# A change to a kernel

A Trainium2 kernel in raw Bass. Each change is traced through the code before it is run; then its result is given, and at the end why.

## The inputs

From the reference program:

~~~python
D_MODEL = 1024
BATCH = 1
SEQ = 2048
DEPTH = 2
GRID_W = 64
CTX_LEN = 256
N_MIXERS = 2
N_A = (DEPTH + 1) // 2
N_B = DEPTH // 2
N_HEADS = 8
NOPE_DIM = 128
ROPE_DIM = 64
V_DIM = 128
Q_LORA = 384
KV_LORA = 256
ATTN_W = N_HEADS * V_DIM
MLA_IN = Q_LORA + KV_LORA + ROPE_DIM + ATTN_W
ROPE_BASE = 10000.0
Q_BLOCK = 128
CONV_W = D_MODEL
CONV_K = 31
CONV_PAD = CONV_K // 2
EPS = 1e-6
kernel_name = "hybrid_mla_conformer_prefix_dit"
_drawn_inputs = setup_inputs
def setup_inputs(seed: int = 0) -> dict:
    key = jax.random.key(seed)
    ks = iter(jax.random.split(key, 32))
    f32 = jnp.float32
    def nrm(shape, scale):
        return jax.random.normal(next(ks), shape, f32) * scale
    d = D_MODEL
    return {
        "x": nrm((BATCH, SEQ, d), 1.0),
        "c": nrm((BATCH, d), 1.0),
        "ctx": nrm((BATCH, CTX_LEN, d), 1.0),
        "c_ctx": nrm((d,), 1.0),
        "w_mod": nrm((DEPTH, d, 3 * d), 0.3 * d ** -0.5),
        "b_mod": nrm((DEPTH, 3 * d), 0.01),
        "g_pre": 1.0 + nrm((DEPTH, d), 0.02),
        "g_post": 1.0 + nrm((DEPTH, d), 0.02),
        "mla_w_in": nrm((N_A, d, MLA_IN), d ** -0.5),
        "mla_g_q": 1.0 + nrm((N_A, Q_LORA), 0.02),
        "mla_w_uq": nrm((N_A, Q_LORA, N_HEADS * (NOPE_DIM + ROPE_DIM)), Q_LORA ** -0.5),
        "mla_g_kv": 1.0 + nrm((N_A, KV_LORA), 0.02),
        "mla_w_ukv": nrm((N_A, KV_LORA, N_HEADS * (NOPE_DIM + V_DIM)), KV_LORA ** -0.5),
        "mla_w_o": nrm((N_A, ATTN_W, d), ATTN_W ** -0.5),
        "cv_w_in": nrm((N_B, d, 3 * CONV_W), d ** -0.5),
        "cv_w_dw": nrm((N_B, CONV_K, 1, CONV_W), CONV_K ** -0.5),
        "cv_b_dw": nrm((N_B, CONV_W), 0.01),
        "cv_g_ln": 1.0 + nrm((N_B, CONV_W), 0.02),
        "cv_b_ln": nrm((N_B, CONV_W), 0.01),
        "cv_w_o": nrm((N_B, CONV_W, d), CONV_W ** -0.5),
    }
def setup_inputs(seed=0):
    import zlib
    import numpy as np
    out = dict(_drawn_inputs(seed))
    spreads = {}
    factors = {'ctx': 5.01,
     'c_ctx': 3.106,
     'b_mod': 3.262,
     'g_pre': 8.0,
     'g_post': 8.0,
     'mla_g_q': 8.0,
     'mla_g_kv': 8.0,
     'cv_b_dw': 46.778,
     'cv_g_ln': 35.909,
     'cv_b_ln': 64.0}
    for name, (base, spread) in spreads.items():
        noise = np.random.default_rng([zlib.crc32(name.encode()), seed]).standard_normal(out[name].shape)
        drawn = base * np.exp(spread * noise) if base else spread * noise
        out[name] = __import__('jax').numpy.asarray(drawn.astype(out[name].dtype))
    for name, factor in factors.items():
        out[name] = (out[name] * factor).astype(out[name].dtype)
    return out
~~~

## The kernel

This version passes the check below. Parts that the changes do not touch are left out, as marked.

~~~python
import itertools
from contextlib import ExitStack
import numpy as np
import concourse.bass as bass
from concourse import mybir
F32 = mybir.dt.float32
F32R = mybir.dt.float32r
ALU = mybir.AluOpType
ACT = mybir.ActivationFunctionType
AXX = mybir.AxisListType.X
P = 128
D = 1024
KD = D // P
SEQ, CTX = 2048, 256
TOK = SEQ + CTX
BLK = 512
NBLK = SEQ // BLK
HEADS, NOPE, ROPE, VDIM = 8, 128, 64, 128
QL, KVL = 384, 256
KQ, KKV = QL // P, KVL // P
CONV_K, PAD = 31, 15
PHASES = 8
CCH = P // PHASES
NCOL = SEQ // PHASES
# ... lines 25 to 29 left out
NCHUNK = 5
# ... lines 31 to 35 left out
class Chain:
    def __init__(self, eng, sem, base=0):
        self.eng, self.sem, self.base, self.n = eng, sem, base, 0
    def __call__(self, ins):
        self.n += 1
        ins.then_inc(self.sem, 1)
        self.eng.wait_ge(self.sem, self.base + self.n)
class Net:
    def __init__(self, nc, stack):
        self.nc, self.stack = nc, stack
    def sem(self, name):
        return self.nc.alloc_semaphore(name=name)
    def sems(self, name, n):
# ... lines 49 to 54 stand in the diff
TURN_AT = ((2, 8, 9), (4, 9, 10), (6, 7, 9))
# ... lines 56 to 64 left out
def placed(nc, name, shape, dtype, at):
    with ExitStack() as st:
        if at:
            st.enter_context(nc.sbuf_tensor("to_" + name, [P, at // 4], F32))
        return st.enter_context(nc.sbuf_tensor(name, shape, dtype))
def load_first(nc, net, sp, pieces):
    for x in pieces:
        if x < 2 * NCHUNK:
            dst, src, sem = ((net.kr_raw, net.kr, net.s_krin), (net.k_raw, net.kn[0], net.s_k1))[x // NCHUNK]
# ... lines 74 to 79 left out
def first_high(nc, net, act, step):
    if step == 0:
        act.wait_ge(net.s_krin, 16 * NCHUNK)
        nc.scalar.activation(net.krhi[:], net.kr_raw[:], ACT.Copy).then_inc(net.s_krhi, 1)
    if step == 1:
        act.wait_ge(net.s_k1, 16 * NCHUNK)
        for c in range(NCHUNK):
            nc.scalar.activation(net.khi[:, chunk(c)], net.k_raw[:, chunk(c)], ACT.Copy).then_inc(net.s_khi, 1)
    if step == 2:
        act.wait_ge(net.s_q[0], 48)
        nc.scalar.activation(net.qhi[:, 0], net.qst[:, 0], ACT.Copy).then_inc(net.s_qhi, 1)
        nc.scalar.activation(net.qr_hl[:, 0], net.qrst[:, 0], ACT.Copy).then_inc(net.s_qhi, 1)
def first_low(nc, net, dve, step):
    if step == 0:
        dve.wait_ge(net.s_krhi, 1)
        nc.vector.tensor_tensor(net.krlo[:], net.kr_raw[:], net.krhi[:].bitcast(F32), ALU.subtract).then_inc(net.s_kr, 1)
    if step == 1:
        for c in range(NCHUNK):
            dve.wait_ge(net.s_khi, c + 1)
            nc.vector.tensor_tensor(net.klo[:, chunk(c)], net.k_raw[:, chunk(c)], net.khi[:, chunk(c)].bitcast(F32),
                                    ALU.subtract).then_inc(net.s_klo, 1)
    if step == 2:
        dve.wait_ge(net.s_qhi, 2)
        nc.vector.tensor_tensor(net.qlo[:, 0], net.qst[:, 0], net.qhi[:, 0].bitcast(F32), ALU.subtract)
        nc.vector.tensor_tensor(net.qr_hl[ROPE:P, 0], net.qrst[ROPE:P, 0], net.qr_hl[ROPE:P, 0].bitcast(F32),
                                ALU.subtract).then_inc(net.s_qlo, 1)
# ... lines 106 to 111 left out
def heads_low(nc, net, dve, p):
    dve.wait_ge(net.s_ohi, p + 1)
    nc.vector.tensor_tensor(net.o_lo[:, p % 2], net.o_raw[:, p % 2], net.o_hi[:, p % 2].bitcast(F32),
                            ALU.subtract).then_inc(net.s_olo, 1)
def w_o0_high(nc, net, act, k):
    act.wait_ge(net.s_w0[k], 16)
    nc.scalar.activation(net.w0hi[:, k], net.w0raw[:, k], ACT.Copy).then_inc(net.s_w0hi, 1)
def w_o0_low(nc, net, dve, k):
# ... lines 120 to 125 stand in the diff
    nc.tensor.matmul(out, whi, xhi, start=first, stop=False)
    nc.tensor.matmul(out, whi, xlo, start=False, stop=False)
    return nc.tensor.matmul(out, wlo, xhi, start=False, stop=last)
# ... lines 129 to 153 left out
def front(nc, net):
# ... lines 155 to 163 left out
        kind, i = name[0], int(name[1])
# ... lines 165 to 167 left out
        if kind in "RG":
# ... lines 169 to 190 left out
    with nc.cleanup_on_exit(), ExitStack() as st:
# ... lines 192 to 195 left out
        whi, wlo = sb("whi", [P, 3, D], F32R), sb("wlo", [P, 3, D], F32R)
# ... lines 197 to 205 left out
        raw = lat[:, 0:6 * BLK].rearrange("p (m n) -> p m n", m=6)
        xn = lat[:, 6 * BLK:11 * BLK].rearrange("p (m n) -> p m n", m=5)
# ... lines 208 to 219 left out
        msum = sb("msum", [P, MOD_FIRST, 2])
# ... lines 221 to 227 stand in the diff
        s_st, s_rst = net.s_st, net.sems("fr_rstored", 2)
        s_c, s_again = net.sems("fr_c_in", 2), net.sems("fr_mod_again", 2)
        (s_small, s_gains, s_csilu, s_mdot, s_mod, s_amul, s_add, s_whi, s_wlo, s_ss, s_rt, s_rx, s_slice, s_h,
         s_hhi, s_hlo, s_out, s_eva, s_evd, s_sq, s_ssum, s_sum, s_root, s_rinv, s_xn, s_xhi, s_xlo, s_cs, s_rob,
         s_rope, s_kr, s_krot, s_const, s_xr, s_rxst, s_rxin, s_xsq, s_xadd, s_xroot, s_xinv) = (net.sem("fr_" + n) for n in (
# ... lines 233 to 236 left out
        mod, amul, cc = net.mod, net.amul, net.cc
        block = st.enter_context(nc.Block())
# ... lines 239 to 493 left out
            def w_high(g):
                n = width_of(seq[g][1])
                act.wait_ge(s_w[g % 3], 16 * (g // 3 + 1))
                if 3 <= g < KD + 2:
                    act.wait_ge(s_slice, g - 2)
                elif g >= 3:
                    act.wait_ge(s_out, first_out[g - 2])
                nc.scalar.activation(whi[:, g % 3, 0:n], w_slot(g)[:, 0:n], ACT.Copy).then_inc(s_whi, 1)
# ... lines 502 to 662 left out
            def w_low(g):
                n = width_of(seq[g][1])
                dve.wait_ge(s_whi, g + 1)
                nc.vector.tensor_tensor(wlo[:, g % 3, 0:n], w_slot(g)[:, 0:n], whi[:, g % 3, 0:n].bitcast(F32),
                                        ALU.subtract).then_inc(s_wlo, 1)
# ... lines 668 to 811 left out
def attention(nc, net):
# ... lines 813 to 819 left out
    WO = 256
    TB = WO // P
    NT = SEQ // P
    RB = BLK // P
    WO_HIGH, WO_LOW, POOL_LOW = 7, 2, 2
    with nc.cleanup_on_exit(), ExitStack() as st:
        to = lambda n, s, at: placed(nc, "ao_" + n, s, F32, at)
        whi, wlo, ohi, olo = net.w0hi, net.w0lo, net.o_hi, net.o_lo
        hb, x1b = to("hb", [P, 4, BLK], 49152), to("ob", [P, 2, D], 57344)
        gpd, ytmp = to("gp", [P, D], 65536), to("tmp", [P, D], 69632)
        xt, junk = to("x", [P, 4, D], 73728), to("junk", [P, D], 124928)
        ss, rr, sx, rx = (to(n, [P, NT], 90112 + 4 * NT * i) for i, n in enumerate(("ss", "rr", "sx", "rx")))
        xn = to("xn", [P, 2 * RB, D], 161792)
        hlast = net.h1raw[:, HOMES[NBLK - 1]]
# ... lines 834 to 850 left out
        og = sb("og", [P, 2, BLK])
# ... lines 852 to 858 stand in the diff
        MCOL = TOK - (NCHUNK - 1) * BLK
# ... lines 860 to 862 left out
        s_g = net.sems("at_g_in", 2)
# ... lines 864 to 876 left out
        s_x, s_st, s_hst = net.sems("ao_x_in", 4), net.sems("ao_stored", 2), net.sems("ao_h_stored", 4)
        s_wlo, s_olo, s_wlo_first, s_olo_first = net.s_w0lo, net.s_olo, net.sem("w_o0_low_first"), net.sem("og_low_first")
        (s_gpd, s_y, s_ss, s_rt, s_rs, s_tmp, s_x1, s_sx, s_rtx, s_rx, s_xn, s_To, s_hid,
# ... lines 880 to 885 stand in the diff
        def index(h, j):
            return h * NBH + j
# ... lines 888 to 891 left out
        def tail(i):
# ... lines 893 to 900 stand in the diff
            return (t, range(2 * i, 2 * i + 2)) if 0 <= t < LB and i < KD // 2 else (t, range(0))
        def width(t):
            return BLK if t < LB else BLK - P
# ... lines 904 to 942 left out
        def _(sp):
# ... lines 944 to 1008 left out
            for n in range(NT):
                if n % TB == 0 and n and n // TB + 1 < NT // TB:
                    p = n // TB + 1
                    sp.wait_ge(s_y, n)
# ... lines 1013 to 1021 stand in the diff
                        store_h(t, k)
                sp.wait_ge(s_x1, n + 1)
                sp.dma_start(net.x1[n * P:(n + 1) * P, :], x1b[:, n % 2]).then_inc(s_st[n % 2], 16)
                if n + 4 < NT:
# ... lines 1026 to 1031 left out
        def _(pe):
# ... lines 1033 to 1124 left out
            def turn(t, k):
# ... lines 1126 to 1131 left out
                for r in range(width(t) // P):
                    mm = nc.tensor.transpose(To[:, n % 2, r * P:(r + 1) * P],
                                             xn[:, t % 2 * RB + r, k * P:(k + 1) * P], net.ident[:])
                mm.then_inc(s_To, 1)
# ... lines 1136 to 1142 stand in the diff
                        c = slice(h * BLK, (h + 1) * BLK)
                        for k in range(KD):
                            pe.wait_ge(net.s_w0hi, k + 1)
                            nc.tensor.matmul(yo[:, n, c], ohi[:, p, k, tok], whi[:, k, c], start=k == 0, stop=False)
                            nc.tensor.matmul(yo[:, n, c], olo[:, p, k, tok], whi[:, k, c], start=False, stop=False)
                for h in range(2):
                    c = slice(h * BLK, (h + 1) * BLK)
                    for k in range(KD):
                        if n == 0:
                            pe.wait_ge(s_wlo_first if k < POOL_LOW else s_wlo, k + 1 if k < POOL_LOW else k + 1 - POOL_LOW)
# ... lines 1153 to 1173 stand in the diff
                act.wait_ge(s_k, h * 16)
                if not (isinstance(h, int) and h == 0):
                    act.wait_ge(s_qk, h * (NBH * QT * NCHUNK) - (NCHUNK - 1 - c))
                nc.scalar.activation(khi[:, chunk(c)], kst[:, chunk(c)], ACT.Copy).then_inc(s_khi, 1)
# ... lines 1178 to 1270 left out
            def stat(n):
# ... lines 1272 to 1278 stand in the diff
                act.wait_ge(s_x1, n + 1)
                act.wait_ge(s_ss, n + 1)
                nc.scalar.activation(junk[:], x1b[:, n % 2], ACT.Square, accum_out=sx[:, n:n + 1]).then_inc(s_sx, 1)
                act.wait_ge(s_sx, n + 1)
                root_mean(nc, net, rx[:, n:n + 1], sx[:, n:n + 1], D).then_inc(s_rtx, 1)
            def modulated(t, k):
                n = t * KD + k
                act.wait_ge(s_To, n + 1)
                if n >= 4 and t < LB:
                    act.wait_ge(s_hst[n % 4], 16 * (n // 4))
                w = width(t)
# ... lines 1290 to 1314 stand in the diff
            def k_low(h, c):
                dve.wait_ge(s_khi, h * NCHUNK + (c + 1))
                nc.vector.tensor_tensor(klo[:, chunk(c)], kst[:, chunk(c)], khi[:, chunk(c)].bitcast(F32),
                                        ALU.subtract).then_inc(s_klo, 1)
# ... lines 1319 to 1433 left out
            def residual(n):
# ... lines 1435 to 1441 stand in the diff
                if n >= 2:
                    dve.wait_ge(s_st[n % 2], 16 * (n // 2))
                nc.vector.tensor_tensor(x1b[:, n % 2], ytmp[:], xt[:, n % 4], ALU.add).then_inc(s_x1, 1)
            def normalise(n):
                dve.wait_ge(s_rtx, n + 1)
                nc.vector.reciprocal(rx[:, n:n + 1], rx[:, n:n + 1]).then_inc(s_rx, 1)
                dve.wait_ge(s_rx, n + 1)
# ... lines 1449 to 1454 stand in the diff
            dve.wait_ge(s_gpd, 16)
# ... lines 1456 to 1466 stand in the diff
            def gate(h, j):
# ... lines 1468 to 1504 left out
def convolution(nc, net, hhi, hlo, z0, zs, qs):
    GROUPS = D // P
# ... lines 1507 to 1509 left out
    W = NCOL
    TB = W // P
    NB = SEQ // W
    HK = KD // 2
    PARTS = P // PHASES
    EACH = D // PARTS
    with nc.cleanup_on_exit(), ExitStack() as st:
# ... lines 1517 to 1526 left out
        warm, ss, rr, gln, bln = (at_byte(n, [P, w], CW_HOME + 11776 + 32 * i) for i, (n, w) in enumerate((
            ("warm", 2), ("ss", 2), ("rr", 2), ("gln", KD), ("bln", KD))))
        xt, ob = at_byte("x", [P, 2, D], 32768), at_byte("ob", [P, 2, D], 53248)
        gp, tmp, junk = (at_byte(n, [P, D], 40960 + 4096 * i) for i, n in enumerate(("gp", "tmp", "junk")))
# ... lines 1531 to 1535 left out
        whi, wlo = sb("whi", [P, 3, D], F32R), sb("wlo", [P, 3, D], F32R)
        sig = sb("sig", [P, 2, BLK])
        ub = sb("ub", [P, 2, PHASES, BLK // PHASES])
        raw = sb("raw", [P, 4, NCOL])
        HALO = OFFS // 2
        uhi, ulo = (sb(n, [P, 2, NCOL + 2 * HALO], F32R) for n in ("uhi", "ulo"))
# ... lines 1542 to 1547 left out
        bdw = sb("bdw", [P, GROUPS * CH])
# ... lines 1549 to 1555 stand in the diff
        s_ubst, s_zst = net.sems("ci_product_stored", 2), net.sems("ci_z_stored", 2)
        s_band = net.sems("ci_band_in", 3)
        s_raw, s_zr, s_acc = net.sems("ci_raw_in", 4), net.sems("ci_z_in", 2), net.sems("ci_acc_stored", 2)
        (s_const, s_pad, s_whi, s_wlo, s_ab, s_g, s_sig, s_mul, s_uhi, s_ulo, s_bhi, s_blo, s_cv,
         s_z, s_zero, s_z0, s_d, s_zs, s_dsq, s_qs, s_ut, s_tap, s_turn, s_gate) = (net.sem("ci_" + n) for n in (
             "const", "pad", "whi", "wlo", "ab", "g", "sig", "mul", "uhi", "ulo", "bhi", "blo",
             "cv", "z", "zero", "z0", "d", "zs", "dsq", "qs", "ut_in", "tap", "turned", "gate"))
        s_h = net.sems("ci_h_in", 2 * (NBLK - 1))
        s_hhi, s_hlo = net.sem("ci_hhi"), net.sem("ci_hlo")
# ... lines 1565 to 1567 left out
        (s_oconst, s_owhi, s_owlo, s_same, s_m, s_all, s_dev, s_m2, s_stat, s_mu, s_rt, s_rs, s_zc, s_zn, s_v, s_vg,
         s_vhi, s_vlo, s_y, s_ss, s_mr, s_rr, s_tmp, s_out) = (net.sem("co_" + n) for n in (
# ... lines 1570 to 1572 left out
        NH = NBLK * KD
        CONST = 48
# ... lines 1575 to 1588 stand in the diff
            return B if (g, s) == (GROUPS - 1, G) else s
        L = GROUPS - 1
        TAIL = ((G, L - 1, 2), (G, L, 0), (C, L, 0), (C, L, 1), (G, L, 1), (C, L, 2), (C, L, 3), (C, L, 4), (G, L - 1, 3),
# ... lines 1592 to 1634 left out
        at = {x: n for n, x in enumerate(sums)}
# ... lines 1636 to 1661 left out
        def columns(dram, g, b):
# ... lines 1663 to 1674 stand in the diff
                _, g, b = x
                m, t = place[x], block_of(b, g)
# ... lines 1677 to 1720 left out
            def load_w1(k):
                if k == 0:
                    sp.wait_ge(s_g, gate_no[G, L, 1] + 1)
                sp.dma_start(net.w1raw[:, k], net.w_o1[:, k]).then_inc(net.s_wo1[k], 16)
            def load_zg(b, k, which):
                dst, src, sem = ((z, net.z_phases, s_zin), (gt, net.gate1, s_gtin))[which]
                sp.dma_start(dst[b % 2][:, k], src[k, :, b].rearrange("g p n -> p g n")).then_inc(
# ... lines 1728 to 1734 stand in the diff
                    sp.wait_ge(s_tap, N_TAP)
                    for k in range(2):
                        sp.wait_ge(s_zst[k], 16 * (nth(L - 1, CH - 1) + 1) // 2)
# ... lines 1738 to 1744 left out
            for x in order:
                kind, g, b = x
                if kind == C:
# ... lines 1748 to 1754 left out
                    if g == L:
                        first_loads(b)
# ... lines 1757 to 1763 stand in the diff
                done = (L if x == TAIL[0] else g) if x == TAIL[0] or x == (G, g, 0) and g < L else None
# ... lines 1765 to 1816 left out
        def _(act):
            def w_high(g, s):
                act.wait_ge(s_w[s], g * 16 + 16)
                if (g, s) == (L, G):
                    act.wait_ge(s_ab, GROUPS * 2 * NBLK)
                elif g:
                    if s == G:
                        act.wait_ge(s_g, g * NBLK)
                    else:
                        act.wait_ge(s_ab, g * 2 * NBLK)
                nc.scalar.activation(whi[:, slot(g, s)], wst[:, s], ACT.Copy).then_inc(s_whi, 1)
            def h_high(n):
                if n >= KD:
                    act.wait_ge(s_h[(n - KD) // 4], 16)
                nc.scalar.activation(h_tile(hhi, n), h_tile(raw_h, n), ACT.Copy).then_inc(s_hhi, 1)
# ... lines 1832 to 1837 left out
            def gate(x):
# ... lines 1839 to 1841 left out
                nc.scalar.activation(ub[:, m % 2].rearrange("p s n -> p n s"),
                                     ps[:, number[x] % 6].rearrange("p (n s) -> p n s", s=PHASES),
# ... lines 1844 to 1849 stand in the diff
                nc.scalar.activation(uhi[:, q % 2, HALO:HALO + NCOL], raw[:, q % 4], ACT.Copy).then_inc(s_uhi, 1)
                act.wait_ge(s_band[n % 3], 16 * (n // 3 + 1))
                nc.scalar.activation(bhi[:, q % 2], band[:, n % 3], ACT.Copy).then_inc(s_bhi, 1)
# ... lines 1853 to 1899 left out
            def stat(b, u):
# ... lines 1901 to 1904 left out
                if n >= 2:
                    act.wait_ge(s_tmp, n - 1)
                nc.scalar.activation(junk[:], yp[:, u], ACT.Square, accum_out=ss[:, u:u + 1]).then_inc(s_ss, 1)
                act.wait_ge(s_ss, n + 1)
                root_mean(nc, net, rr[:, u:u + 1], ss[:, u:u + 1], D).then_inc(s_mr, 1)
            def weights_high(first, last):
# ... lines 1911 to 1924 stand in the diff
                    for y in parts_at(x):
# ... lines 1926 to 1929 left out
                for y in weights_at(x):
# ... lines 1931 to 1948 stand in the diff
                    square_before(TAPPED[i], q)
# ... lines 1950 to 1984 left out
            stat(NB - 1, 1)
# ... lines 1986 to 1992 stand in the diff
                m, n, src = place[x], pair(x), ps[:, number[x] % 6]
                dve.wait_ge(s_ab, 2 * n + 2)
# ... lines 1995 to 2005 left out
            def tap(n):
                i, t = n // CONV_K, n % CONV_K
                g = TAPPED[i]
                u = ut[:, t:t + SEQ]
                if t == 0:
                    dve.wait_ge(s_ut, 16 * (i + 1))
                    if i:
                        dve.wait_ge(s_turn, PHASES * i)
                    nc.vector.tensor_scalar(acc[:], u, tw[:, g, 0:1], tb[:, g:g + 1], ALU.mult, ALU.add).then_inc(s_tap, 1)
                else:
# ... lines 2016 to 2054 left out
            def h_low(n):
                dve.wait_ge(s_hhi, n + 1)
                nc.vector.tensor_tensor(h_tile(hlo, n), h_tile(raw_h, n), h_tile(hhi, n).bitcast(F32),
                                        ALU.subtract).then_inc(s_hlo, 1)
# ... lines 2059 to 2112 left out
            def first_part(step, i):
# ... lines 2114 to 2132 left out
                if step == "low":
# ... lines 2134 to 2149 stand in the diff
            dve.wait_ge(s_zero, 1)
            for x in order:
# ... lines 2152 to 2157 left out
                for y in weights_at(x):
# ... lines 2159 to 2170 stand in the diff
                    nc.vector.tensor_copy(pick[:], phase[:].unsqueeze(2).to_broadcast([P, PHASES, P])).then_inc(s_same, 1)
                if x == (G, L - 1, 3):
# ... lines 2173 to 2235 left out
        @block.tensor
        def _(pe):
# ... lines 2238 to 2254 stand in the diff
                    if x == (G, L, 2) and k == HK - 1:
                        pe.wait_ge(s_m, 1)
                        pe.wait_ge(s_same, 2)
                        nc.tensor.matmul(pall[:, 0:W], same[:].rearrange("p c s -> p (c s)"), mean[:], start=True,
                                         stop=True).then_inc(s_all, 1)
                mm.then_inc(s_g if kind == G else s_ab, 1)
            def convolve(g, q):
# ... lines 2262 to 2266 left out
                for j in range(OFFS):
                    c = slice(j * P, (j + 1) * P)
                    mm = split3(nc, ps[:, 6 + q % 2, 0:NCOL], bhi[:, q % 2, c], blo[:, n % 3, c], uhi[:, q % 2, j:j + NCOL],
# ... lines 2270 to 2309 left out
            for b in range(1, NB):
                for u in range(TB):
# ... lines 2312 to 2315 left out
                    for h in range(2):
                        c = slice(h * BLK, (h + 1) * BLK)
                        for k in range(KD):
# ... lines 2319 to 2322 left out
                            mm = split3(nc, yp[:, u, c], vhi[b % 2][:, k, tok], vlo[b % 2][:, k, tok],
# ... lines 2324 to 2327 left out
def build(nc, io, out):
    with ExitStack() as stack:
        net = Net(nc, stack)
        sb = lambda n, s, d=F32: stack.enter_context(nc.sbuf_tensor(n, s, d))
        scratch = lambda n, s: nc.dram_tensor(n, s, F32, kind="Internal").ap()
        net.x, net.ctx, net.c_cols, net.out = io["x"], io["ctx"], io["c_cols"], out
        net.w_first, net.x_first = io["w_first"], io["x_first"]
        net.x_cols, net.ctx_cols = io["x_cols"], io["ctx_cols"]
        net.w_mod, net.b_mod, net.g_pre, net.g_post = io["w_mod"], io["b_mod"], io["g_pre"], io["g_post"]
        net.c_rows, net.w_modr, net.w_front, net.g_q, net.g_kv = (
            io[n] for n in ("c_rows", "w_modr", "w_front", "g_q", "g_kv"))
        net.w_o0, net.cv_w_in, net.bands, net.b_dw = io["w_o0"], io["cv_w_in"], io["bands"], io["b_dw"]
# ... lines 2340 to 2345 stand in the diff
        net.qr = scratch("q_rope", [HEADS // 2, P, SEQ])
        net.qr_heads = net.qr.rearrange("t (e p) n -> (t e) p n", e=2)
        net.kn = scratch("k_nope", [HEADS, P, TOK])
        net.kr = scratch("k_rope", [P, TOK])
        net.v = scratch("values", [NKT, P, HEADS * VDIM])
        net.og = scratch("attn_gated", [HEADS, P, SEQ])
        net.x1 = scratch("x1", [SEQ, D])
        net.h1 = scratch("h1", [KD, P, SEQ])
        net.u_phases = scratch("u_phases", [KD, P, PHASES, NCOL])
        net.u_rows = scratch("u_rows", [len(TAPPED), P, SEQ])
        net.u_chunks = net.u_phases.rearrange("g (q c) s n -> (g q) (c s) n", c=CCH)
        net.z_phases = scratch("z_phases", [KD, P, PHASES, NCOL])
        net.z_chunks = net.z_phases.rearrange("g (q c) s n -> (g q) (c s) n", c=CCH)
        net.gate1 = scratch("silu_gate1", [KD, P, PHASES, NCOL])
        net.rl_row = scratch("reciprocal_row", [1, BLK])
        net.gp_row = scratch("gate_rows", [2 * KD, P])
        net.gp_flat = net.gp_row.rearrange("(l k) p -> l (k p)", l=2)
        net.ident, net.ones = sb("ident", [P, P]), sb("ones", [P, P])
        net.eps = sb("eps", [P, 1])
        net.phase = sb("phase", [P, PHASES])
        net.s_wo1 = net.sems("w_o1_in", KD)
        net.s_cw = net.sems("cv_w_in", 3)
        net.s_w0, net.s_o = net.sems("w_o0_in", KD), net.sems("og_in", 2)
        net.s_w0hi, net.s_w0lo, net.s_ohi, net.s_olo = (net.sem(n) for n in ("w_o0_high", "w_o0_low", "og_high", "og_low"))
        net.s_st = net.sems("fr_stored", 4)
        net.s_q = net.sems("q_in", 2)
        net.s_k1, net.s_krin, net.s_krhi, net.s_kr, net.s_khi, net.s_klo, net.s_qhi, net.s_qlo = (net.sem(n) for n in (
            "first_k_in", "kr_in", "kr_high", "kr_low", "k_high", "k_low", "q_high", "q_low"))
        net.s_ogst, net.s_rowst = net.sems("og_stored", 2), net.sem("rows_stored")
        net.mod = sb("mod", [P, 6 * KD, 2])
        net.amul = sb("amul", [P, 2, KD, 2])
        net.cc = sb("c_silu", [P, KD, 2])
        net.bm = sb("b_mod", [P, MOD_TILES])
        net.gpre, net.gpost = sb("g_pre", [P, 2, KD]), sb("g_post", [P, 2, KD])
        held = NBLK * KD * BLK * 4
        net.w0hi, net.w0lo, net.w0raw = (placed(nc, n, [P, KD, D], d, at) for n, d, at in (
            ("w_o0_hi", F32R, 0), ("w_o0_lo", F32R, 92160), ("w_o0_raw", F32, 92160)))
        net.o_hi, net.o_lo, net.o_raw = (placed(nc, n, [P, 2, KD, NCOL], d, at) for n, d, at in (
            ("og_hi", F32R, 129024), ("og_lo", F32R, 145408), ("og_raw", F32, 145408)))
        net.khi, net.klo, net.krhi, net.krlo = (placed(nc, n, [P, TOK], F32R, FIRST_HOME + 4 * TOK * i)
                                                for i, n in enumerate(("at_khi", "at_klo", "at_krhi", "at_krlo")))
        net.mod_raw = placed(nc, "w_mod_raw", [P, KD, D], F32, 0)
        net.k_raw, net.kr_raw = (placed(nc, n, [P, TOK], F32, FIRST_HOME + 4 * TOK * i)
                                 for i, n in ((1, "k_raw"), (3, "kr_raw")))
        net.qst, net.qrst, net.qhi, net.qlo, net.qr_hl = (
            placed(nc, n, [P, 2, BLK], d, FIRST_HOME + 16 * TOK + 8 * BLK * i) for i, (n, d) in enumerate((
                ("at_qst", F32), ("at_qrst", F32), ("at_qhi", F32R), ("at_qlo", F32R), ("at_qr", F32R))))
# ... lines 2393 to 2398 stand in the diff
        front(nc, net)
        attention(nc, net)
        convolution(nc, net, hhi, hlo, z0, zs, qs)
def constants():
    half = ROPE // 2
# ... lines 2404 to 2477 left out
~~~

## The check

Each version is built for the chip and then run in the instruction-level simulator with its race detector on. The run must end, and the outputs must be finite and agree with the reference within bounds. A version can fail by a data race, a semaphore race, a deadlock, NaN or inf, wrong values, a read of memory that it has not written, or a refusal by the build. The simulator fills memory that was never written with NaN and refuses most reads of bytes that still belong to an earlier tile.

## Change 1, to the kernel above

~~~diff
--- before.py
+++ after.py
@@ -49,6 +49,9 @@
         return [self.sem(f"{name}{i}") for i in range(n)]
 CW_HOME = 194560
 HOMES = (0, 1, 3, 2)
+FIRST_WEIGHTS, FIRST_LOWS, FIRST_HIGHS = 209152, (73728, 145408), (167936, 49152)
+FIRST_BLOCKS, SPLIT_BLOCKS = (1, 3, 0, 2), (3, 0, 2, 1)
+FIRST_DONE = (KD - 1, 3)
 FIRST_HOME = 110592
 TAPPED = (0, 2, 4)
 LOAD_AT = ((0, 8), (2, 8), (4, 9))
@@ -120,6 +123,12 @@
     dve.wait_ge(net.s_w0hi, k + 1)
     nc.vector.tensor_tensor(net.w0lo[:, k], net.w0raw[:, k], net.w0hi[:, k].bitcast(F32),
                             ALU.subtract).then_inc(net.s_w0lo, 1)
+def first_tile(halves, k):
+    return halves[k // (KD // 2)][:, k % (KD // 2)]
+def first_step(nc, net, out, side, k):
+    c = slice(k * P, (k + 1) * P)
+    return split3(nc, out, net.first_whi[:, side, c], net.first_wlo[:, side, c], first_tile(net.first_hi, k),
+                  first_tile(net.first_lo, k), k == 0, k == KD - 1)
 def root_mean(nc, net, out, sums, n):
     return nc.scalar.activation(out, sums, ACT.Sqrt, scale=1.0 / n, bias=net.eps[:])
 def split3(nc, out, whi, wlo, xhi, xlo, first, last):
@@ -221,7 +230,7 @@
         sx, rx = sb("sx", [P, R]), sb("rx", [P, R])
         gq, gkv = sb("gq", [P, KQ]), sb("gkv", [P, KKV])
         wst2 = sb("w2", [P, D])
-        ps = st.enter_context(nc.psum_tensor("fr_ps", [P, KD, BLK], F32))
+        ps = net.ps
         SUM = ps[:, 4:6]
         s_xc = net.sems("fr_x_cols_in", KD)
         s_mw, s_w = net.sems("fr_mod_in", MOD_FIRST), net.sems("fr_w_in", 3)
@@ -852,7 +861,7 @@
         wmod = sb("wmod", [P, 2, KD, P])
         gp = sb("gp", [P, 2 * KD])
         gpT = sb("gpT", [2 * KD, P])
-        ps = st.enter_context(nc.psum_tensor("at_ps", [P, 8, BLK], F32))
+        ps = net.ps
         S, T, O = ps[:, 0:NCHUNK], ps[:, NCHUNK:NCHUNK + 2], ps[:, NCHUNK + 2]
         yo, To = ps[:, 0:6].rearrange("p (n h) c -> p n (h c)", h=2), ps[:, 6:8]
         MSTEPS = 3
@@ -880,6 +889,8 @@
          s_Tl) = (net.sem("ao_" + n) for n in (
              "gp", "y", "ss", "rt", "rs", "tmp", "x1", "sx", "rtx", "rx", "xn", "T", "h",
              "T_last"))
+        s_fin = net.sems("ao_first_in", 2)
+        s_fwhi, s_fwlo, s_fhi, s_flo = (net.sem("ao_first_" + n) for n in ("whi", "wlo", "hi", "lo"))
         mod, amul = net.mod, net.amul
         GP_AT, GPT_AT, GPT_AFTER = 11, 15, 6
         block = st.enter_context(nc.Block())
@@ -893,8 +904,11 @@
             p = first_pair[i] + len(PAIRS_AFTER[i]) - 1
             return 2 * p, 2 * p + 1
         LB = NBLK - 1
+        WEIGHTS_AT, PARTS_AT = NT - 4, NT - 2
         HK = KD // 2
-        EARLY = HK + 1
+        EARLY = HK
+        def y_home(n):
+            return n % 3 if n < NT - 1 else 1
         def turned(n, half):
             spot = 2 * n + half - (2 * RB + 1)
             t, i = spot // (2 * RB), spot % (2 * RB)
@@ -1013,9 +1027,18 @@
                     j = p * WO // BLK
                     sp.wait_ge(net.s_ogst[j % 2], 16 * (HEADS * NBLK // 2 - (j < 2)))
                     load_heads(nc, net, sp, p)
-                if n == NT - TB:
+                if n == WEIGHTS_AT - 2:
                     for i in range(3):
                         sp.dma_start(net.cw[:, i], net.cv_w_in[i]).then_inc(net.s_cw[i], 16)
+                if n == PARTS_AT:
+                    t = FIRST_BLOCKS[0]
+                    for k in range(4):
+                        sp.wait_ge(s_hst[k], 16 * (t + 1) * KD // 4)
+                    sp.wait_ge(s_y, n)
+                    for half in range(2):
+                        k = slice(half * HK, (half + 1) * HK)
+                        sp.dma_start(net.first_raw[half][:], net.h1[k, :, t * BLK:(t + 1) * BLK].rearrange("k p n -> p k n")
+                                     ).then_inc(s_fin[half], 16)
                 for spot in ((n - 1, 1), (n, 0)):
                     t, ks = turned(*spot)
                     for k in ks:
@@ -1136,7 +1159,7 @@
             for n in range(NT):
                 pe.wait_ge(s_olo if n // TB else s_olo_first, max(1, n // TB))
                 if n >= 3:
-                    pe.wait_ge(s_tmp, n - 2)
+                    pe.wait_ge(s_tmp, n - 2 if n < NT - 1 else n - 1)
                 p, tok = n // TB % 2, slice((n % TB) * P, (n % TB + 1) * P)
                 if n == 0:
                     for h in range(2):
@@ -1153,21 +1176,30 @@
                             mm = nc.tensor.matmul(yo[:, n, c], ohi[:, p, k, tok], wlo[:, k, c], start=False,
                                                   stop=k == KD - 1)
                         else:
-                            mm = split3(nc, yo[:, n % 3, c], ohi[:, p, k, tok], olo[:, p, k, tok],
+                            mm = split3(nc, yo[:, y_home(n), c], ohi[:, p, k, tok], olo[:, p, k, tok],
                                         whi[:, k, c], wlo[:, k, c], k == 0, k == KD - 1)
                     if h == 1:
                         mm.then_inc(s_y, 1)
                     t, ks = turned(n, h)
                     for k in ks:
                         turn(t, k)
+            pe.wait_ge(s_fwlo, 2)
             for k in range(KD):
+                if k < FIRST_DONE[0]:
+                    pe.wait_ge(s_flo, k + 1)
+                    first_step(nc, net, ps[:, 0], 0, k)
+                else:
+                    first_step(nc, net, ps[:, 1], 1, 0)
                 turn(LB, k)
             pe.wait_ge(s_xn, NT)
+            pe.wait_ge(s_tmp, NT - 1)
             for half in range(2):
                 for k in range(half * HK, (half + 1) * HK):
-                    mm = nc.tensor.transpose(yo[:, 1, k * P:(k + 1) * P], xn[:, (NT - 1) % (2 * RB), k * P:(k + 1) * P],
+                    mm = nc.tensor.transpose(yo[:, 2, k * P:(k + 1) * P], xn[:, (NT - 1) % (2 * RB), k * P:(k + 1) * P],
                                              net.ident[:])
                 mm.then_inc(s_Tl, 1)
+            for k in range(1, FIRST_DONE[1]):
+                first_step(nc, net, ps[:, 1], 1, k)
         @block.scalar
         def _(act):
             def k_high(h, c):
@@ -1272,7 +1304,7 @@
                 act.wait_ge(s_y, n + 1)
                 if n:
                     act.wait_ge(s_sx, n)
-                nc.scalar.activation(junk[:], yo[:, n % 3], ACT.Square, accum_out=ss[:, n:n + 1]).then_inc(s_ss, 1)
+                nc.scalar.activation(junk[:], yo[:, y_home(n)], ACT.Square, accum_out=ss[:, n:n + 1]).then_inc(s_ss, 1)
                 act.wait_ge(s_ss, n + 1)
                 root_mean(nc, net, rr[:, n:n + 1], ss[:, n:n + 1], D).then_inc(s_rt, 1)
             def stat_x1(n):
@@ -1290,25 +1322,44 @@
                 to = hb[:, n % 4] if t < LB else hlast[:, k, 0:w]
                 nc.scalar.activation(to, To[:, n % 2, 0:w], ACT.Identity, scale=amul[:, 1, k, 0:1],
                                      bias=mod[:, 3 * KD + k, 0:1]).then_inc(s_hid, 1)
+            def first_weights_high(i):
+                act.wait_ge(net.s_cw[i], 16)
+                nc.scalar.activation(net.first_whi[:, i], net.cw[:, i], ACT.Copy).then_inc(s_fwhi, 1)
+            def first_high(half):
+                act.wait_ge(s_fin[half], 16)
+                if half == 0:
+                    act.wait_ge(s_To, LB * KD)
+                else:
+                    for k in range(4):
+                        act.wait_ge(s_hst[k], 16 * LB * KD // 4)
+                for k in range(half * HK, (half + 1) * HK):
+                    nc.scalar.activation(first_tile(net.first_hi, k), first_tile(net.first_raw, k), ACT.Copy).then_inc(s_fhi, 1)
             for k in range(WO_HIGH, KD):
                 w_o0_high(nc, net, act, k)
             heads_high(nc, net, act, 1)
             for n in range(NT):
                 if n % TB and n // TB and n // TB + 1 < NT // TB:
                     heads_high(nc, net, act, n // TB + 1)
+                if n == WEIGHTS_AT:
+                    for i in range(2):
+                        first_weights_high(i)
                 t, ks = turned(n, 0)
                 for k in ks:
                     modulated(t, k)
+                if n == PARTS_AT:
+                    first_high(0)
                 stat(n)
                 t, ks = turned(n, 1) if n + 1 < NT else (LB, range(EARLY))
                 for k in ks:
                     modulated(t, k)
                 stat_x1(n)
+                if n == PARTS_AT:
+                    first_high(1)
             for k in range(EARLY, KD):
                 modulated(LB, k)
             act.wait_ge(s_Tl, 1)
             for k in range(HK):
-                nc.scalar.activation(hlast[:, k, BLK - P:BLK], yo[:, 1, k * P:(k + 1) * P], ACT.Identity,
+                nc.scalar.activation(hlast[:, k, BLK - P:BLK], yo[:, 2, k * P:(k + 1) * P], ACT.Identity,
                                      scale=amul[:, 1, k, 0:1], bias=mod[:, 3 * KD + k, 0:1])
         @block.vector
         def _(dve):
@@ -1435,7 +1486,7 @@
                 dve.wait_ge(s_rt, n + 1)
                 nc.vector.reciprocal(rr[:, n:n + 1], rr[:, n:n + 1]).then_inc(s_rs, 1)
                 dve.wait_ge(s_rs, n + 1)
-                nc.vector.scalar_tensor_tensor(out=ytmp[:], in0=yo[:, n % 3], scalar=rr[:, n:n + 1], in1=gpd[:],
+                nc.vector.scalar_tensor_tensor(out=ytmp[:], in0=yo[:, y_home(n)], scalar=rr[:, n:n + 1], in1=gpd[:],
                                                op0=ALU.mult, op1=ALU.mult).then_inc(s_tmp, 1)
                 dve.wait_ge(s_tmp, n + 1)
                 dve.wait_ge(s_x[n % 4], 16 * (n // 4 + 1))
@@ -1449,6 +1500,11 @@
                 if n >= 2 * RB:
                     dve.wait_ge(s_To, (n // RB - 1) * KD)
                 nc.vector.tensor_scalar(xn[:, n % (2 * RB)], x1b[:, n % 2], rx[:, n:n + 1], None, ALU.mult).then_inc(s_xn, 1)
+            def first_low(half):
+                for k in range(half * HK, (half + 1) * HK):
+                    dve.wait_ge(s_fhi, k + 1)
+                    nc.vector.tensor_tensor(first_tile(net.first_lo, k), first_tile(net.first_raw, k),
+                                            first_tile(net.first_hi, k).bitcast(F32), ALU.subtract).then_inc(s_flo, 1)
             for k in range(WO_LOW, KD):
                 w_o0_low(nc, net, dve, k)
             heads_low(nc, net, dve, 1)
@@ -1456,11 +1512,20 @@
             for n in range(NT):
                 if n % TB and n // TB and n // TB + 1 < NT // TB:
                     heads_low(nc, net, dve, n // TB + 1)
+                if n == WEIGHTS_AT:
+                    for i in range(2):
+                        dve.wait_ge(s_fwhi, i + 1)
+                        nc.vector.tensor_tensor(net.first_wlo[:, i], net.cw[:, i], net.first_whi[:, i].bitcast(F32),
+                                                ALU.subtract).then_inc(s_fwlo, 1)
+                if n == PARTS_AT:
+                    first_low(0)
                 residual(n)
                 normalise(n)
+                if n == PARTS_AT:
+                    first_low(1)
             dve.wait_ge(s_Tl, 2)
             for k in range(HK, KD):
-                nc.vector.tensor_scalar(hlast[:, k, BLK - P:BLK], yo[:, 1, k * P:(k + 1) * P], amul[:, 1, k, 0:1],
+                nc.vector.tensor_scalar(hlast[:, k, BLK - P:BLK], yo[:, 2, k * P:(k + 1) * P], amul[:, 1, k, 0:1],
                                         mod[:, 3 * KD + k, 0:1], ALU.mult, ALU.add)
         @block.gpsimd
         def _(pool):
@@ -1549,7 +1614,7 @@
         zb = sb("zb", [P, 2, NCOL])
         ut = sb("ut", [P, SEQ + 2 * PAD + 2])
         acc = sb("acc", [P, SEQ])
-        ps = st.enter_context(nc.psum_tensor("ci_ps", [P, 8, BLK], F32))
+        ps = net.ps
         yp = ps[:, 0:4].rearrange("p (u h) n -> p u (h n)", u=2)
         pst, pall = [ps[:, 7], ps[:, 6]], ps[:, 6]
         s_w = net.s_cw
@@ -1575,14 +1640,15 @@
         def home(b):
             return HOMES[b]
         def split_behind(n):
-            m = KD + 4 * (n + 1)
-            return (range(KD, KD + 4), range(KD + 4, m + 4)) if n == 0 else (range(m, min(m + 4, NH)), range(0))
+            return range(KD + 4 * (n - 1), KD + 4 * n) if 1 <= n <= 2 * (NBLK - 1) else ()
+        def split_weights(g, s):
+            return 3 * g + s - 1
         block = st.enter_context(nc.Block())
         B, A, G, C = range(4)
         def h_tile(t, n):
-            return t[:, home(block_of(n // KD)), n % KD]
+            return t[:, home(SPLIT_BLOCKS[n // KD]), n % KD]
         def block_of(i, g=0):
-            return (i + NBLK - 1) % NBLK if g == 0 else i
+            return FIRST_BLOCKS[i] if g == 0 else i
         def nth(g, q):
             return BY_PE.index(g) * CH + q
         def slot(g, s):
@@ -1663,12 +1729,14 @@
             return dram[g, :, :, b * (BLK // PHASES):(b + 1) * (BLK // PHASES)]
         @block.sync
         def _(sp):
-            for b in range(NBLK - 1):
+            for i, b in enumerate(SPLIT_BLOCKS[1:]):
+                if i:
+                    sp.wait_ge(s_ab, 2)
                 for half in range(2):
                     k = slice(half * KD // 2, (half + 1) * KD // 2)
                     sp.dma_start(raw_h[:, home(b), k], net.h1[k, :, b * BLK:(b + 1) * BLK].rearrange("k p n -> p k n")
-                                 ).then_inc(s_h[2 * b + half], 16)
-                if b == 0:
+                                 ).then_inc(s_h[2 * i + half], 16)
+                if i == 0:
                     for dst, src in ((bdw, net.b_dw), (tw, net.tap_w), (tb, net.tap_b)):
                         sp.dma_start(dst[:], src).then_inc(s_const, 16)
             def store_u(x):
@@ -1728,7 +1796,7 @@
                     s_last[which] if k.start == L else sem[b % 2], 16)
             def first_loads(q):
                 if q == 1:
-                    sp.wait_ge(s_wlo, 3 * GROUPS)
+                    sp.wait_ge(s_wlo, split_weights(L, G))
                     for dst, src in ((gln[:], net.g_ln), (bln[:], net.b_ln)):
                         sp.dma_start(dst, src).then_inc(s_oconst, 16)
                 if q == 5:
@@ -1757,7 +1825,8 @@
                     continue
                 n = 2 * b + kind
                 if kind != G and g < L and n < 3:
-                    sp.wait_ge(s_wlo, g * 3 + (n + 1))
+                    if g or n == G:
+                        sp.wait_ge(s_wlo, split_weights(g, n))
                     load_w(sp, g + 1, n)
                 if kind == A:
                     store_u(x)
@@ -1844,6 +1913,8 @@
                                      ACT.Silu).then_inc(s_gate, 1)
             def high_parts(g, q):
                 n = nth(g, q)
+                if n == 0:
+                    act.wait_ge(s_pad, 1)
                 act.wait_ge(s_raw[q % 4], BY_PE.index(g) * 32 + 16 * (q // 4 + 1))
                 if n >= 2:
                     act.wait_ge(s_cv, n - 1)
@@ -1911,14 +1982,9 @@
                 for k in range(first, last):
                     act.wait_ge(net.s_wo1[k], 16)
                     nc.scalar.activation(owhi[:, k], ow_raw[:, k], ACT.Copy).then_inc(s_owhi, 1)
-            w_high(0, B)
-            for n in range(4):
-                h_high(n)
-            w_high(0, A)
-            for n in range(4, KD):
+            for n in range(KD):
                 h_high(n)
             act.wait_ge(s_const, CONST)
-            act.wait_ge(s_pad, 1)
             for x in order[:-2]:
                 kind, g, b = x
                 if kind == C:
@@ -1931,18 +1997,19 @@
                     w_high(*y)
                 for y in parts_at(x):
                     high_parts(*y)
-                late = split_behind(2 * b + kind) if g == 0 and kind != G else ((), ())
-                for y in late[0]:
-                    h_high(y)
+                if x == (B, 0, 1):
+                    act.wait_ge(s_ab, 2)
+                    w_high(0, G)
+                if g == 0 and kind != G:
+                    for y in split_behind(2 * b + kind):
+                        h_high(y)
                 if kind == B:
                     sigmoid(x)
                 if x == (G, L - 1, 3):
                     weights_high(0, 2)
                 if kind == G:
                     gate(x)
-                for y in late[1]:
-                    h_high(y)
-                if x == (B, g, 0) and g < L:
+                if x == (B, g, 0) and 0 < g < L:
                     w_high(g, G)
                 if x in summed_at:
                     i, q = summed_at[x]
@@ -1986,7 +2053,7 @@
         @block.vector
         def _(dve):
             def w_low(g, s):
-                dve.wait_ge(s_whi, g * 3 + (s + 1))
+                dve.wait_ge(s_whi, split_weights(g, s))
                 nc.vector.tensor_tensor(wlo[:, slot(g, s)], wst[:, s], whi[:, slot(g, s)].bitcast(F32), ALU.subtract).then_inc(s_wlo, 1)
             def product(x):
                 _, g, b = x
@@ -2134,16 +2201,8 @@
                     dve.wait_ge(s_vhi, i + 1)
                     nc.vector.tensor_tensor(vlo[0][:, ks], v[:, ks], vhi[0][:, ks].bitcast(F32),
                                             ALU.subtract).then_inc(s_vlo, 1)
-            w_low(0, B)
-            for n in range(4):
+            for n in range(KD):
                 h_low(n)
-            w_low(0, A)
-            for n in range(4, KD):
-                h_low(n)
-            nc.vector.memset(uhi[:].bitcast(F32), 0.0)
-            nc.vector.memset(ulo[:].bitcast(F32), 0.0).then_inc(s_pad, 1)
-            nc.vector.memset(ut[:, 0:PAD], 0.0)
-            nc.vector.memset(ut[:, PAD + SEQ:], 0.0)
             nc.vector.memset(zs[:], 0.0)
             nc.vector.memset(qs[:], 0.0).then_inc(s_zero, 1)
             dve.wait_ge(s_const, CONST)
@@ -2159,12 +2218,19 @@
                     w_low(*y)
                 for y in parts_at(x):
                     low_parts(*y)
+                if x == (B, 0, 1):
+                    w_low(0, G)
                 if g == 0 and kind != G:
-                    for y in itertools.chain(*split_behind(2 * b + kind)):
+                    for y in split_behind(2 * b + kind):
                         h_low(y)
                 if kind == A:
                     product(x)
-                if x == (A, g, 0) and g < L:
+                if x == (A, 0, 0):
+                    nc.vector.memset(uhi[:].bitcast(F32), 0.0)
+                    nc.vector.memset(ulo[:].bitcast(F32), 0.0).then_inc(s_pad, 1)
+                    nc.vector.memset(ut[:, 0:PAD], 0.0)
+                    nc.vector.memset(ut[:, PAD + SEQ:], 0.0)
+                if x == (A, g, 0) and 0 < g < L:
                     w_low(g, G)
                 if x == (G, L, 1):
                     nc.vector.tensor_copy(same[:], phase[:].unsqueeze(1).to_broadcast([P, CCH, PHASES])).then_inc(s_same, 1)
@@ -2238,17 +2304,22 @@
             def product(x):
                 kind, g, b = x
                 n, block = number[x], b if kind == G else block_of(b, g)
-                if b == 0:
-                    pe.wait_ge(s_wlo, g * 3 + (kind + 1))
+                if b == 0 and (g or kind == G):
+                    pe.wait_ge(s_wlo, split_weights(g, kind))
                 if n >= 6:
                     before = products[n - 6]
                     if before[0] == G:
                         pe.wait_ge(s_gate, gate_no[before] + 1)
                     else:
                         pe.wait_ge(s_sig if before[0] == B else s_mul, pair(before) + 1)
+                if g == b == 0 and kind != G:
+                    for k in range(FIRST_DONE[kind], KD):
+                        mm = first_step(nc, net, ps[:, n % 6], kind, k)
+                    mm.then_inc(s_ab, 1)
+                    return
                 for k in range(KD):
-                    if g == 0 and kind == B:
-                        pe.wait_ge(s_hlo, (block + 1) % NBLK * KD + k + 1)
+                    if g == 0 and kind != A:
+                        pe.wait_ge(s_hlo, SPLIT_BLOCKS.index(block) * KD + k + 1)
                     w = slot(g, kind)
                     mm = split3(nc, ps[:, n % 6], whi[:, w, k * P:(k + 1) * P], wlo[:, w, k * P:(k + 1) * P],
                                 hhi[:, home(block), k], hlo[:, home(block), k], k == 0, k == KD - 1)
@@ -2340,6 +2411,7 @@
         net.tap_w, net.tap_b = io["tap_w"], io["tap_b"]
         net.g_ln, net.b_ln, net.w_o1 = io["g_ln"], io["b_ln"], io["w_o1"]
         net.ident_in, net.phase_in, net.rope_tab = (io[n] for n in ("ident", "phase", "rope_tab"))
+        net.ps = stack.enter_context(nc.psum_tensor("ps", [P, 8, BLK], F32))
         net.x_roots = scratch("x_roots", [NBLK + 1, BLK])
         net.gate0 = scratch("silu_gate0", [HEADS, P, SEQ])
         net.qn = scratch("q_nope", [HEADS, P, SEQ])
@@ -2393,6 +2465,11 @@
         net.h1raw = placed(nc, "h1raw", [P, NBLK, KD, BLK], F32, 0)
         net.cw = placed(nc, "cv_w", [P, 3, D], F32, CW_HOME)
         net.w1raw = placed(nc, "w_o1_raw", [P, KD, D], F32, 0)
+        net.first_whi, net.first_wlo = (placed(nc, "first_" + n, [P, 2, D], F32R, FIRST_WEIGHTS + 8 * D * i)
+                                        for i, n in enumerate(("whi", "wlo")))
+        net.first_raw, net.first_lo, net.first_hi = (
+            [placed(nc, "first_%s%d" % (n, i), [P, KD // 2, BLK], d, at) for i, at in enumerate(homes)]
+            for n, d, homes in (("raw", F32, FIRST_LOWS), ("lo", F32R, FIRST_LOWS), ("hi", F32R, FIRST_HIGHS)))
         hlo, hhi = (placed(nc, n, [P, NBLK, KD, BLK], F32R, at) for n, at in (("h1lo", 0), ("h1hi", held)))
         z0, zs, qs = (placed(nc, n, [P, NCOL], F32, 2 * held + i * 4 * NCOL)
                       for i, n in enumerate(("z_first", "z_sum", "z_square_sum")))
~~~

### Trace

1. The diff in order.
   - Constants: FIRST_WEIGHTS 209152, FIRST_LOWS, FIRST_HIGHS, FIRST_BLOCKS (1,3,0,2), SPLIT_BLOCKS (3,0,2,1), FIRST_DONE (7,3).
   - `first_tile` and `first_step`: a split3 over `net.first_whi/wlo/hi/lo`.
   - One `net.ps` replaces three per-phase PSUM tensors.
   - Attention: semaphores s_fin, s_fwhi, s_fwlo, s_fhi, s_flo; EARLY 5 to 4; `y_home`; `cw` load moved from n=14 to n=10; block 1 of h1 loaded at n=14; first steps into banks 0 and 1; last transposes moved to `yo[:, 2]`.
   - Convolution: split order, raw_h loads, `split_weights` counts, removal of `w_high/w_low(0, B)` and `(0, A)`, later memsets, a special path for (B,0,0) and (A,0,0).
   - `build`: the placed `first_*` tiles.

2. PSUM in attention. Is bank 0 or 1 still read when `first_step(..., ps[:, 0], 0, k)` starts? n=12 has home 0 and n=15 now has home 1. Before n=15 the PE waits `s_tmp` >= 14, so the residual reads of n=0..13 are done, and `s_rt` puts the Square reads before those. Banks 0 and 1 are free. Home 2 (n=14) is retaken by the transposes after `pe.wait_ge(s_tmp, NT - 1)`, which is 15. The rest run on banks 2 to 7, so no bank is shared.

3. SBUF homes of the first tiles, 8192 bytes each.
   - `first_raw[0]` 73728..81920 is xt slots 0 and 1. They were last read by residual(12) and (13), and sp waited `s_x1` >= 14 in trip 13.
   - `first_raw[1]` 145408..153600 is og_lo slot 0, last used by p=6 (n=12,13); sp waits `s_y` >= 14.
   - `first_hi[0]` 167936..176128 covers parts of xn slots 1 to 3. Act waits `s_To` >= 24, so blocks 0..2 are transposed, while n=12..15 use slots 4..7.
   - `first_hi[1]` 49152..57344 is exactly hb. Act waits each `s_hst[k]` >= 96, which is six stores per slot.
   - All four close.

4. Is block 1 of h1 in DRAM before the load? sp waits `s_hst[k]` >= 16*2*8/4 = 64, four stores per slot, covering blocks 0 and 1. A fifth store per slot follows only after act has waited for 64 to reuse the slot, so the count is not filled early.

5. Deadlock at n=14 and 15. `turned` gives block 2 spots 16..19, that is (12,1), (13,0), (13,1), (14,0), so 24 transposes exist when act waits for 24. DVE `first_low(0)` needs act's `first_high(0)`, so that and the load behind `s_fin[0]`. `first_high(1)` follows stat_x1(14), which needs residual(14), issued before `first_low(1)`. PE k=4 needs `s_flo` 5, available before residual(15). With EARLY 4, stat_x1(15) precedes modulated(LB,4), while PE stalls at most on To. No cycle.

6. The `cw` load at n=10. sp first runs the p=6 branch of the same trip, j=3, waiting `s_ogst[1]` for its full 256; `s_ogst[0]` was full at p=4. Every og store is over, so the attention phase has finished with that memory. Act waits `s_cw[i]` >= 16 before reading.

7. Convolution counts. `split_weights(g, s)` = 3g+s-1: (0,G) is 1, (1,B) 2, (1,A) 3, (1,G) 4, (7,G) 22. The total 22 = 1 + 7*3 therefore leaves no place for (0,B) or (0,A).

8. h splits. `split_behind` gives 8..11 at (A,0,0) up to 28..31 at (B,0,3). Tile 8 is block 0, home 0: hhi bytes 65536 onward, tiles 8..11 end at 73728, just below `first_lo[0]`. Tiles 12..15 follow act's `s_ab` >= 2. The raw load of block 2 lands at 49152 and sp waits `s_ab` 2 for it. PE (B,0,1) uses block 3, index 0, so `s_hlo` 1..8. These agree. (B,0,0) and (A,0,0) finish k=7 and k=3..7 in banks 0 and 1, assuming n=0 and n=1, and increment s_ab once each.

9. Moved memsets: DVE runs them after `product((A,0,0))`, whose wait is `s_ab` >= 2, and act now waits `s_pad` at n == 0 of high_parts. This closes.

10. Who writes the weights for (B,0,1)? In the PE `product`, the early return is `if g == b == 0 and kind != G`, so b=1 goes on to the general loop: `w = slot(g, kind)` and `whi[:, w, ...]`, `wlo[:, w, ...]`. slot(0,B)=0 and slot(0,A)=1. These are the convolution's own `whi, wlo = sb("whi", [P, 3, D], F32R), ...`, unchanged by the diff. The removed lines `w_high(0, B)`, `w_high(0, A)`, `w_low(0, B)`, `w_low(0, A)` were the writers. The only group 0 split left is `w_high(0, G)` into slot 2.

11. Could `first_whi` be the same bytes as `whi`? first_whi is [P,2,D], with first_wlo 8192 bytes further on. The convolution's whi spans 12288 bytes, with a separate wlo tile. For both pairs to coincide, whi slot 2 would have to be wlo slot 0, which two live stack tiles cannot do. No alias covers both.

12. Could the unseen `weights_at` supply (0,B) and (0,A)? Its body is left out. But each `w_high` increments `s_whi` and each `w_low` waits for `split_weights`; (0,B) would wait for -1 and (0,A) for 0, and two additional increments would break 1 for (0,G). sp also refills `cw[:, 0]` and `cw[:, 1]` with group 1 without a wait for group 0 (`if g or n == G`). The printed code plans no such split. The waits also let PE through: at b=1 there is no `s_wlo` wait, only `s_hlo`.

13. Weighing. The attention additions, PSUM sharing and counts hold. On every schedule, product (B,0,1) reads `whi` and `wlo` slot 0 before anything in the convolution has written them; the bytes are either untouched or left by tiles of earlier phases. (w_high(1,B) waits `s_ab` 8, so it cannot arrive first.) The first failure forecast is a refused read of memory not written under that name, ahead of any comparison of values.

Verdict before the run: it reads memory that it has not written, or goes out of bounds (chance of passing: 7 in 100).

### Result

The version read memory that it had not written, or went out of bounds.

~~~text
RuntimeError: Attempt to read data for sbuf tensor ci_whi (id: 211) accessed memory that's potentially conflicting with
  - og_hi (line 72, 
~~~

## Trying a fix

Steps 10 to 13 found this fault. The printed message is cut, but its `ci_whi` is the tile that `product` reads for (B,0,1), and its conflicting `og_hi` is an earlier tile on those bytes. Group 0's B and A must read `net.first_whi` and `net.first_wlo` instead.

~~~diff
--- before.py
+++ after.py
@@ -2322,5 +2322,6 @@
                         pe.wait_ge(s_hlo, SPLIT_BLOCKS.index(block) * KD + k + 1)
                     w = slot(g, kind)
-                    mm = split3(nc, ps[:, n % 6], whi[:, w, k * P:(k + 1) * P], wlo[:, w, k * P:(k + 1) * P],
+                    wh, wl = (whi, wlo) if g or kind == G else (net.first_whi, net.first_wlo)
+                    mm = split3(nc, ps[:, n % 6], wh[:, w, k * P:(k + 1) * P], wl[:, w, k * P:(k + 1) * P],
                                 hhi[:, home(block), k], hlo[:, home(block), k], k == 0, k == KD - 1)
                     if x == (G, L, 2) and k == HK - 1:
~~~

Both first tiles hold kinds B and A at indices 0 and 1, which `slot` returns, and the PE waited for `s_fwlo` 2 in attention. No count changes, so the 22 splits still fit. The new risk is lifetime: the first weights must now survive until `s_ab` 8, and a convolution tile with a left-out home, such as `ut` with its early memsets, might cover them. The missing group 0 splits suggest that the layout allows for this. Chance of passing: 86 in 100.

The patched version failed with a data race.

~~~text
RaceCondition: Single-core race (core 0)
WRITE(ci_ut) without proper synchronization with prior op READ(first_whi) which is PE instruction #10584, but this WRITE is only synchronized with PE instructions through #10534.
Prior Instruction I-26036 :  PE Matmult out=[dt.float32@ps_set+2048:[[4096, 128], [1, 512]]] in=[dt.float32r@h1lo_set:[[16384, 128], [1, 512]], dt.float32r@first_whi_set:[[2048, 128], [1, 128]]] start_tensor_calc=False stop_tensor_calc=False tile_size=(128, 128) tile_position=(0, 0) 
Current Instruction I-24478 : DVE Memset out=[dt.float32@ci_ut_set:[[2080, 128], [1, 15]]] mode=Const constant=0 
~~~

### A second try, on top of the first

The first fault is gone: `first_whi` is now read, and another fault that the missing read hid now shows. DVE's Memset of `ci_ut`, 15 columns, is `ut[:, 0:PAD]`, on bytes of `first_whi`. It follows `product` of (A,0,0), whose wait is `s_ab` >= 2, so it is ordered only behind PE instruction #10534. PE instruction #10584 reads `first_whi` into `ps` offset 2048, bank 4, which is (B,0,2). Change 1 put the memsets at (A,0,0), too early once these weights serve all of group 0. The last such read is in (A,0,3), whose DVE product waits for `s_ab` >= 8. Both `ut` memsets can go behind it. `uhi` and `ulo` stay. An explicit wait keeps the pads ordered before the taps.

~~~diff
--- before.py
+++ after.py
@@ -2229,6 +2229,8 @@
                     nc.vector.memset(uhi[:].bitcast(F32), 0.0)
                     nc.vector.memset(ulo[:].bitcast(F32), 0.0).then_inc(s_pad, 1)
+                if x == (A, 0, 3):
                     nc.vector.memset(ut[:, 0:PAD], 0.0)
-                    nc.vector.memset(ut[:, PAD + SEQ:], 0.0)
+                    nc.vector.memset(ut[:, PAD + SEQ:], 0.0).then_inc(s_pad, 1)
+                    dve.wait_ge(s_pad, 2)
                 if x == (A, g, 0) and 0 < g < L:
                     w_low(g, G)
~~~

At (A,0,3) DVE has waited for all eight group 0 products, so no PE read of `first_whi` or `first_wlo` remains. The taps need the stored product of that same trip, so the pads are still in time. The second `s_pad` increment follows the one that act's wait for 1 counts. The remaining risk is another convolution tile, `acc` or a left-out one, written over the first weights too early; `acc` is likely written only behind `s_ut`. Chance of passing: 84 in 100.

The patched version passed the check.

The run confirms both mends together; neither the added wait nor either moved memset was tested alone, and the patched version was not run on a chip. The patch cures both faults, giving up only the early place of the `ut` memsets. "All eight group 0 products" are the eight of kinds B and A; G has four more. The try guessed at left-out lines for (B,0,2), `s_ab` >= 8 and the taps' dependence on that trip's product.

## Why change 1 failed

The check refuses most reads of bytes that still belong to an earlier tile. Before the change, `w_high` and `w_low` for (0,B) and (0,A) wrote slots 0 and 1, each before the first product that reads it. The change removed them, and `w_high(1, B)` waits for `s_ab` 8, so it cannot fill slot 0 first.

The second fault has its own rule, from the race detector: a write over another tile's bytes must be ordered behind every read of those bytes. Before the repair the first weights were last read in (A,0,0), so memsets behind `s_ab` >= 2 were late enough. Reading those weights for all four blocks moves their last read to (A,0,3).

The result on a chip would be wrong too: by the code, the matmuls of the failing version would use leftover bytes of earlier tiles, og_hi among them, as weights and give wrong products. Not run.

The trace in hindsight. The forecast was right. Steps 10 to 12 decided it, and they hold: the early return covers only b = 0, no alias covers both pairs, and the counts leave no place for a later split. Recounted: `split_weights(7, G)` is 22 = 1 + 7*3, (0,B) would wait for -1, and `w_high(1, B)` and `w_high(1, A)` wait for `s_ab` 8.

Step 12 met the left-out body of `weights_at` and argued from the printed counts; the result settles that doubt. Step 6's claim that attention "has finished with that memory" is an inference over left-out lines. The result also settles step 13's open choice: bytes of an earlier tile lie there; the message names og_hi before it is cut.

Step 9 closes the moved memsets for the failing version, whose last read of the first weights is in (A,0,0). It does not carry over once b = 1 to 3 read them, as the first try's run showed; the patched version needs the `ut` memsets later.

To carry over. When a change moves the first group's weights to new tiles and removes the old splits, follow every later loop trip that still indexes the old tiles, not only the special-cased first one, and name the writer of each slot it reads. When a repair makes those trips read the new tiles, look again at every write that lands on the new tiles' bytes.
